# A change to a kernel

A Trainium2 kernel in Tile for eight cores. Each change is traced through the code before it is run; then its result is given, and at the end why.

## The inputs

From the reference program:

~~~python
D_MODEL = 1024
BATCH = 1
SEQ = 512
DEPTH = 1
MIX_W = 1024
CONV_K = 3
CONV_GROUPS = 8
N_HEADS = 16
HEAD_DIM = 64
N_KV = 4
HPG = N_HEADS // N_KV
KV_W = N_KV * HEAD_DIM
L_CMP = 32
STRIDE_CMP = 16
CMP_HIDDEN = 128
L_SEL = 64
N_SEL_BLOCKS = 16
WINDOW = 512
Q_BLOCK = 16
CHUNK = 128
GM_GROUPS = 8
GM_GW = MIX_W // GM_GROUPS
N_BRANCH = 3
EPS = 1e-6
NEG = -1e30
A_OFF = 0
A_COLS = 4 * MIX_W
B_OFF = A_OFF + A_COLS
B_COLS = 2 * MIX_W + 6 * KV_W + 3 * N_HEADS
C_OFF = B_OFF + B_COLS
C_COLS = 3 * MIX_W
G_OFF = C_OFF + C_COLS
G_COLS = N_BRANCH * D_MODEL
IN_COLS = G_OFF + G_COLS
kernel_name = "hybrid_conv_nsa_gmlp_gated_block"
_first_inputs = setup_float32
_narrow_inputs = setup_float32
~~~

The reference program's inputs, by name, type and shape, before any split over the cores:

~~~text
x: bfloat16 [1, 512, 1024]
c: bfloat16 [1, 1024]
g_pre: bfloat16 [1, 1024]
g_post: bfloat16 [1, 1024]
w_ada: bfloat16 [1, 1024, 3072]
b_ada: bfloat16 [1, 3072]
w_in: bfloat16 [1, 1024, 13872]
conv_w: bfloat16 [1, 3, 1024]
conv_b: bfloat16 [1, 1024]
pos_ck: bfloat16 [1, 32, 64]
w_ck1: bfloat16 [1, 2048, 128]
w_ck2: bfloat16 [1, 128, 64]
pos_cv: bfloat16 [1, 32, 64]
w_cv1: bfloat16 [1, 2048, 128]
w_cv2: bfloat16 [1, 128, 64]
ln_g: bfloat16 [1, 1024]
ln_b: bfloat16 [1, 1024]
w_s: bfloat16 [1, 8, 128, 128]
b_s: bfloat16 [1, 8, 128]
w_br: bfloat16 [1, 3, 1024, 1024]
w_out: bfloat16 [1, 1024, 1024]
~~~

## The kernel

This version passes the check below. Lines that stand in the diff are not repeated here, as marked.

~~~python
import numpy as np
from contextlib import ExitStack
from concourse import mybir
import concourse.bass as bass
AF = mybir.ActivationFunctionType
ALU = mybir.AluOpType
AX = mybir.AxisListType
BF = mybir.dt.bfloat16
F32 = mybir.dt.float32
ET = mybir.EngineType
G8 = [list(range(8))]
BIG = 1e30
EPS = 1e-6
def input_shard_spec():
    r8 = ("core_a", "core_b", "hbm")
    return {
        "c": (None, r8),
        "w_ada": (None, r8, None),
        "w_ck1": (None, None, "hbm"),
        "w_cv1": (None, None, "hbm"),
        "conv_w": (None, None, r8),
        "conv_b": (None, r8),
        "ln_g": (None, r8),
        "ln_b": (None, r8),
        "w_s": (None, r8, None, None),
        "b_s": (None, r8, None),
        "w_br": (None, None, None, r8),
    }
def kernel(tc, ins, outs):
    nc = tc.nc
    slopes = np.zeros((8, 128, 2), np.float32)
    for r in range(8):
        for h in range(2):
            slopes[r, :, h] = -(np.float32(2.0) ** np.float32(-8.0 * (2 * r + h + 1) / 16))
    slopes_d = nc.inline_tensor(slopes.reshape(8 * 128, 2), name="alibi_slopes")
    with ExitStack() as es:
        body(tc, nc, es, ins, outs, slopes_d)
def body(tc, nc, es, ins, outs, slopes_d):
    PE, V, S, G, SP = nc.tensor, nc.vector, nc.scalar, nc.gpsimd, nc.sync
    P = es.enter_context(tc.sbuf_pool(name="const", bufs=1))
    T = es.enter_context(tc.sbuf_pool(name="tmp", bufs=2))
    PP = es.enter_context(tc.psum_pool(name="pp", bufs=3))
    PS = es.enter_context(tc.psum_pool(name="psc", bufs=2))
    PT = es.enter_context(tc.psum_pool(name="ptr", bufs=2))
    PO = es.enter_context(tc.psum_pool(name="po", bufs=1))
    es.enter_context(tc.manual_schedule(engines={ET.PE, ET.Activation, ET.DVE, ET.SP}))
    def bank():
        return PP.tile([128, 512], F32, name="proj", tag="proj")
    def sb(shape, dtype, name):
        return P.tile(shape, dtype, name=name)
    wi = ins["w_in"][0].rearrange("(k p) c -> p k c", p=128)
    x2 = sb([64, 1024], BF, "x2")
    cT = sb([128, 1], BF, "cT")
    rows = sb([40, 128], BF, "rows")
    chr_ = sb([6, 128], BF, "chr_")
    slp = sb([128, 2], F32, "slp")
    wada = sb([128, 3072], BF, "wada")
    SP.dma_start(out=wada[:, 0:2048], in_=ins["w_ada"][0, :, 0:2048])
    SP.dma_start(out=cT[:], in_=ins["c"][0].rearrange("(p o) -> p o", o=1))
    apid = S.partition_id()
    S.dma_start(out=x2[:], in_=ins["x"][0, bass.ds(apid * 64, 64), :])
    vpid = V.partition_id()
    dum = sb([128, 2], F32, "dum")
    V.memset(dum[:], 0.0)
    S.activation(dum[:, 1:2], dum[:, 0:1], AF.Gelu_apprx_tanh)
    SP.dma_start(out=rows[0:24, :], in_=ins["b_ada"][0].rearrange("(j p) -> j p", p=128))
    SP.dma_start(out=rows[24:32, :], in_=ins["g_pre"][0].rearrange("(j p) -> j p", p=128))
    SP.dma_start(out=rows[32:40, :], in_=ins["g_post"][0].rearrange("(j p) -> j p", p=128))
    pid = SP.partition_id()
    g = pid // 2
    def wpart(t, c0, cols, off, dyn):
        return SP.dma_start(out=t[:, :, c0:c0 + cols], in_=wi[:, :, bass.ds(dyn + off, cols)])
    def wblock(off, name):
# ... lines 74 to 82 stand in the diff
    G.memset(ones[:], 1.0)
    ident = sb([128, 128], BF, "ident")
    G.affine_select(out=ident[:], in_=ones[:], pattern=[[-1, 128]], base=0, channel_multiplier=1, compare_op=ALU.is_equal, fill=0.0)
    mhalf = sb([128, 4], F32, "mhalf")
    G.memset(mhalf[:], -0.5)
    dmm = sb([128, 512], BF, "dmm")
    V.memset(dmm[:], 0.0)
    ss = sb([64, 2], F32, "ss")
    sqj = sb([64, 1024], BF, "sqj")
    ct2 = sb([128, 1], F32, "ct2")
    S.activation(ct2[:], cT[:], AF.Tanh, scale=0.5)
    sc_ = sb([128, 1], F32, "sc_")
    V.scalar_tensor_tensor(out=sc_[:], in0=ct2[:], scalar=1.0, in1=cT[:], op0=ALU.add, op1=ALU.mult)
    sc = sb([128, 1], BF, "sc")
    V.tensor_scalar_mul(sc[:], sc_[:], 0.5)
    S.activation(sqj[:, 0:512], x2[:, 0:512], AF.Square, accum_out=ss[:, 0:1])
    V.tensor_tensor_reduce(out=sqj[:, 512:1024], in0=x2[:, 512:1024], in1=x2[:, 512:1024], scale=1.0, scalar=1024 * EPS, op0=ALU.mult, op1=ALU.add, accum_out=ss[:, 1:2])
    pada = bank()
    for j in range(16):
        PE.matmul(pada[:, j:j + 1], wada[:, j * 128:(j + 1) * 128], sc[:], start=True, stop=True)
    adap = sb([128, 16], F32, "adap")
    rs = sb([64, 1], F32, "rs")
    V.tensor_scalar(out=rs[:], in0=ss[:, 0:1], scalar1=ss[:, 1:2], scalar2=1.0 / 1024, op0=ALU.add, op1=ALU.mult)
    adac = S.copy(adap[:], pada[:, 0:16])
    powi = G.tensor_tensor(out=rs[:], in0=rs[:], in1=mhalf[0:64, 0:1], op=ALU.pow)
    adag = sb([128, 8, 16], F32, "adag")
    prow = PT.tile([128, 1024], BF, name="prow", tag="tr")
    PE.transpose(prow[:, 0:40], rows[:], ident[0:40, 0:40])
    vecs = sb([128, 40], F32, "vecs")
    V.tensor_copy(vecs[:], prow[:, 0:40])
    def warm(n):
        for i in range(n):
            dps = PP.tile([128, 512], F32, name="dps", tag="proj")
            PE.matmul(dps[:], dmm[:, 0:128], dmm[:], start=True, stop=True)
    warm(2)
    dh = sb([64, 64], BF, "dh")
    dl = sb([64, 64], BF, "dl")
    V.tensor_scalar_mul(dh[:], ident[0:64, 0:64], rs[:])
    V.scalar_tensor_tensor(out=dl[:], in0=ident[0:64, 0:64], scalar=rs[:], in1=dh[:], op0=ALU.mult, op1=ALU.subtract)
    pxt = [PT.tile([128, 512], F32, name="pxt", tag="tr") for i in range(2)]
    for k in range(8):
        for j, d_ in enumerate((dh, dl)):
            PE.matmul(pxt[k // 4][:, (k % 4) * 64:(k % 4) * 64 + 64], x2[:, k * 128:(k + 1) * 128], d_[:], start=(j == 0), stop=(j == 1))
    ada = sb([128, 24], F32, "ada")
    Am = sb([128, 8], F32, "Am")
    hs = [sb([128, 4, 64], BF, "hs%d" % i) for i in range(2)]
    xg = [sb([128, 4, 8, 64], BF, "xg%d" % i) for i in range(2)]
    with tc.collective(replica_groups=G8, shared_outs=[adag[:], xg[0][:], xg[1][:]], sems=3) as cc:
        trig = []
        i1 = cc.remote_dma_broadcast_einops(adag[:], adap[:], remote_sem=cc.sems[0], repeat="R p f -> S p R f")
        cc.wait_inc(cc.sems[0], i1, acquire=[adag[:]])
        V.tensor_reduce(out=ada[:, 0:16], in_=adag[:].rearrange("p r j -> p j r"), axis=AX.X, op=ALU.add)
        V.tensor_tensor(out=ada[:, 0:16], in0=ada[:, 0:16], in1=vecs[:, 0:16], op=ALU.add)
        V.scalar_tensor_tensor(out=Am[:], in0=ada[:, 8:16], scalar=1.0, in1=vecs[:, 24:32], op0=ALU.add, op1=ALU.mult)
        for i in range(2):
            for k in range(4):
                src = pxt[i][:, k * 64:k * 64 + 64]
                kk = 4 * i + k
                if i:
                    S.activation(hs[i][:, k, :], src, AF.Identity, scale=Am[:, kk:kk + 1], bias=ada[:, kk:kk + 1])
                else:
                    V.tensor_scalar(out=hs[i][:, k, :], in0=src, scalar1=Am[:, kk:kk + 1], scalar2=ada[:, kk:kk + 1], op0=ALU.mult, op1=ALU.add)
            i2 = cc.remote_dma_broadcast_einops(xg[i][:], hs[i][:], remote_sem=cc.sems[1 + i], repeat="R p k t -> S p k R t")
            trig.append(cc.last_trigger)
# ... lines 147 to 176 stand in the diff
    wsn = sb([128, 128], BF, "wsn")
    SP.dma_start(out=wsn[:], in_=ins["w_s"][0, 0])
# ... lines 179 to 202 stand in the diff
    distc = sb([128, 4, 32], F32, "distc")
    rowm = sb([128, 1], F32, "rowm")
    with tc.issue_after(trig[1].ins):
        G.iota(dist[:], pattern=[[1, 512]], base=-384, channel_multiplier=-1, allow_small_or_imprecise_dtypes=True)
        G.iota(distc[:], pattern=[[128, 4], [-16, 32]], base=-31, channel_multiplier=1, allow_small_or_imprecise_dtypes=True)
        G.memset(rowm[:], 1.0)
        G.affine_select(out=rowm[:], in_=rowm[:], pattern=[[0, 1]], base=-31, channel_multiplier=1, compare_op=ALU.is_ge, fill=0.0)
        swp = sb([128, 128], BF, "swp")
        G.tensor_copy(swp[:, 0:64], ident[:, 64:128])
        G.tensor_copy(swp[:, 64:128], ident[:, 0:64])
        for h in range(2):
            G.tensor_scalar(out=Tc[:, h], in0=distc[:], scalar1=slp[:, h:h + 1], scalar2=-1.0, op0=ALU.mult, op1=ALU.mult)
            G.affine_select(out=Tc[:, h], in_=Tc[:, h], pattern=[[128, 4], [-16, 32]], base=-31, channel_multiplier=1, compare_op=ALU.is_ge, fill=BIG)
        for h in range(2):
            G.tensor_scalar(out=Tb[:, h, :], in0=dist[:], scalar1=slp[:, h:h + 1], scalar2=None, op0=ALU.mult)
            G.affine_select(out=Tb[:, h, :], in_=Tb[:, h, :], pattern=[[-1, 512]], base=384, channel_multiplier=1, compare_op=ALU.is_ge, fill=BIG)
        G.memset(Tc[:, :, :, 31:32], BIG)
        onesb = sb([128, 128], BF, "onesb")
        G.memset(onesb[:], 1.0)
    def mmT(ps, w, ks=range(8)):
        for n in ks:
            PE.matmul(ps[:], w[:, n, :], hTk[n], start=(n == 0), stop=(n == 7))
    def projT(w):
# ... lines 226 to 231 stand in the diff
    ps = projT(wkk)
    S.copy(ka[:], ps[:])
    ps = projT(wq)
    pk2 = bank()
    PE.matmul(pk2[:], swp[:], ka[:], start=True, stop=True)
    S.mul(qT[:], ps[:], -0.125)
    V.tensor_copy(kb_[:], pk2[:])
    kx = {1: (ka, kb_), 2: (kb_, ka)}
    vnat = sb([128, 4, 128], BF, "vnat")
    gth = sb([128, 4, 6], F32, "gth")
    gco = sb([128, 4, 6], F32, "gco")
    for tt in range(4):
        ps = bank()
        for k in range(8):
            PE.matmul(ps[:, 0:134], hTk[k][:, tt * 128:(tt + 1) * 128], wn[:, k, :], start=(k == 0), stop=(k == 7))
        V.tensor_copy(vnat[:, tt, :], ps[:, 0:128])
        S.activation(gth[:, tt, :], ps[:, 128:134], AF.Tanh, scale=0.5)
    V.tensor_scalar(out=gco[:], in0=gth[:], scalar1=1.0, scalar2=0.25, op0=ALU.add, op1=ALU.mult)
# ... lines 250 to 319 stand in the diff
    sCv = sC[:].rearrange("p h q j -> p (h q) j")
    mC = sb([128, 8], F32, "mC")
    pCf = sb([128, 8, 32], F32, "pCf")
    lc = sb([128, 2, 4], F32, "lc")
# ... lines 324 to 333 stand in the diff
        for rp in range(4):
# ... lines 335 to 344 stand in the diff
            for h in range(2):
                rr = slice(64 * h, 64 * h + 64)
# ... lines 347 to 352 stand in the diff
        S.activation(pCf[:].rearrange("p a j -> p (a j)"), sCv.rearrange("p a j -> p (a j)"), AF.Exp, scale=-1.0)
    def cmp_weights():
        V.tensor_reduce(out=lcv, in_=pCf[:], axis=AX.X, op=ALU.add)
        V.reciprocal(lcv, lcv)
# ... lines 357 to 393 stand in the diff
            (r,) = cc.sems
            inc = cc.remote_dma_broadcast_einops(dst[:], src, remote_sem=r, repeat="R p f -> S p R f")
            cc.wait_inc(r, inc, acquire=[dst[:]])
            lasttrig.append(cc.last_trigger)
        return dst
    yg = {}
    lasttrig = []
    def post_b(ps):
        V.tensor_tensor(out=yAT[:], in0=ps[:], in1=cv[:], op=ALU.mult)
        yg[0] = allgather(yAT[:], "yAg", "a")
    def post_g(i):
# ... lines 405 to 411 stand in the diff
    gv_ = gco[:].rearrange("p q (h b) -> p q h b", b=3)
    po = PO.tile([128, 512], F32, name="po", tag="po")
    yBT = sb([128, 512], BF, "yBT")
    U = {}
    def scores(u):
        qt, b = units[u]
        L = (qt + 1) * 128
        sp = []
        for h in range(2):
            rr = slice(64 * h, 64 * h + 64)
            s_ = PS.tile([128, 512], F32, name="s_", tag="sc")
            PE.matmul(s_[:, 0:L], qT[rr, qt * 128:(qt + 1) * 128], kx[b][h][rr, 0:L], start=True, stop=True)
            sp.append(s_)
        st = [T.tile([128, 512], F32, name="st%d" % h) for h in range(2)]
        mn = T.tile([128, 2], F32, name="mn", bufs=3)
        for h in range(2):
            V.tensor_tensor_reduce(out=st[h][:, 0:L], in0=sp[h][:, 0:L], in1=Tb[:, h, 512 - L:512], scale=1.0, scalar=3.0e38,
                                   op0=ALU.add, op1=ALU.min, accum_out=mn[:, h:h + 1])
        U[u] = dict(st=st, mn=mn)
    def exps(u):
        qt, b = units[u]
        L = (qt + 1) * 128
        pe = [T.tile([128, 512], BF, name="pe%d" % h) for h in range(2)]
        for h in range(2):
            S.activation(pe[h][:, 0:L], U[u]["st"][h][:, 0:L], AF.Exp, scale=-1.0, bias=U[u]["mn"][:, h:h + 1], accum_out=lsum[:, qt, h * 3 + b:h * 3 + b + 1])
        U[u]["pe"] = pe
    def coefs(u):
        qt, b = units[u]
        cf = T.tile([128, 2], F32, name="cf", bufs=3)
        V.reciprocal(cf[:], lv[:, qt, :, b])
# ... lines 442 to 448 stand in the diff
        L = (qt + 1) * 128
        pts = [T.tile([128, 512], BF, name="pts%d" % h) for h in range(2)]
        for h in range(2):
            ptp = PT.tile([128, 512], F32, name="ptp", tag="tr")
            for kb in range(qt + 1):
                PE.matmul(ptp[:, kb * 128:(kb + 1) * 128], U[u]["pe"][h][:, kb * 128:(kb + 1) * 128], U[u]["dg"][:, h, :], start=True, stop=True)
            if h == 1 and qt >= 2:
                V.tensor_copy(pts[h][:, 0:L], ptp[:, 0:L])
            else:
                S.copy(pts[h][:, 0:L], ptp[:, 0:L])
        U[u]["pts"] = pts
    def pvs(u):
        qt, b = units[u]
        qs = slice(qt * 128, (qt + 1) * 128)
        for kb in range(qt + 1):
            for h in range(2):
                PE.matmul(po[64 * h:64 * h + 64, qs], vnat[:, kb, (b - 1) * 64:b * 64], U[u]["pts"][h][:, kb * 128:(kb + 1) * 128],
                          start=(b == 1 and kb == 0), stop=False, skip_group_check=True)
    wmT = sb([128, 128], BF, "wmT")
    mv = sb([128, 4, 2], F32, "mv")
    rsd = sb([128, 4], F32, "rsd")
    vn = sb([128, 4, 128], BF, "vn")
    Rb = sb([128, 128], F32, "Rb")
    yCT = sb([128, 512], BF, "yCT")
    spt = sb([128, 4, 128], F32, "spt")
    def c_prep():
        pws = PT.tile([128, 1024], BF, name="pws", tag="tr")
        PE.transpose(pws[:, 0:128], wsn[:], ident[:])
        S.copy(wmT[:], pws[:, 0:128])
        G.affine_select(out=wmT[:], in_=wmT[:], pattern=[[1, 128]], base=0, channel_multiplier=-1, compare_op=ALU.is_ge, fill=0.0)
    def c_norm():
        bc = sb([128, 4, 8, 6], F32, "bc")
        G.tensor_copy(bc[:], bsg[:].rearrange("p r (t s) -> p t r s", t=4))
        for tt in range(4):
            V.bn_aggr(mv[:, tt, :], bc[:, tt].rearrange("p r s -> p (r s)"))
        V.tensor_scalar(out=rsd[:], in0=mv[:, :, 1], scalar1=EPS, scalar2=None, op0=ALU.add)
        G.tensor_tensor(out=rsd[:], in0=rsd[:], in1=mhalf[:], op=ALU.pow)
    def c_vn():
        for tt in range(4):
            V.tensor_scalar(out=vn[:, tt, :], in0=gv[:, tt, :], scalar1=mv[:, tt, 0:1], scalar2=rsd[:, tt:tt + 1], op0=ALU.subtract, op1=ALU.mult)
    def c_spatial():
        prs = bank()
        PE.matmul(prs[:, 0:128], onesb[:], wmT[:], start=True, stop=True)
        psp = bank()
        for tt in range(4):
            PE.matmul(psp[:, tt * 128:(tt + 1) * 128], vn[:, tt, :], wmT[:], start=True, stop=True)
        V.scalar_tensor_tensor(out=Rb[:], in0=prs[:, 0:128], scalar=chf[:, 5:6], in1=bsb[:], op0=ALU.mult, op1=ALU.add)
        V.tensor_scalar_mul(Rb[:], Rb[:], 0.5)
        V.scalar_tensor_tensor(out=spt[:], in0=psp[:].rearrange("p (a f) -> p a f", a=4), scalar=chh[:, 4:5], in1=Rb[:].unsqueeze(1).to_broadcast([128, 4, 128]), op0=ALU.mult, op1=ALU.add)
        V.tensor_tensor(out=yCT[:], in0=spt[:].rearrange("p a f -> p (a f)"), in1=gu[:], op=ALU.mult)
        yg[2] = allgather(yCT[:], "yCg", "c")
    ggb = sb([128, 256], F32, "ggb")
    gg = sb([128, 8], F32, "gg")
    gh = sb([128, 8], BF, "gh")
    gl_ = sb([128, 8], BF, "gl_")
    gd = [sb([128, 8, 128], BF, "gd%d" % i) for i in range(2)]
    self4 = sb([128, 128], F32, "self4")
    with tc.issue_after(trig[1].ins):
        for q in range(4):
            G.tensor_tensor(out=self4[:, 32 * q:32 * q + 32], in0=ident[:, 0:32], in1=ident[:, 32:64], op=ALU.add)
            for j in (2, 3):
                G.tensor_tensor(out=self4[:, 32 * q:32 * q + 32], in0=self4[:, 32 * q:32 * q + 32], in1=ident[:, 32 * j:32 * j + 32], op=ALU.add)
    adap2 = sb([128, 8], F32, "adap2")
    adag2 = sb([128, 8, 8], F32, "adag2")
    def gate_sums():
        pa = bank()
        for j in range(8):
            PE.matmul(pa[:, j:j + 1], wada[:, 2048 + j * 128:2048 + (j + 1) * 128], sc[:], start=True, stop=True)
        S.copy(adap2[:], pa[:, 0:8])
        with tc.collective(replica_groups=G8, shared_outs=[adag2[:]], sems=1, stream="g") as cc:
            (r,) = cc.sems
            inc = cc.remote_dma_broadcast_einops(adag2[:], adap2[:], remote_sem=r, repeat="R p f -> S p R f")
            cc.wait_inc(r, inc, acquire=[adag2[:]])
    def gate_vec():
        V.tensor_reduce(out=gg[:], in_=adag2[:].rearrange("p r j -> p j r"), axis=AX.X, op=ALU.add)
        V.tensor_tensor(out=gg[:], in0=gg[:], in1=vecs[:, 16:24], op=ALU.add)
        V.tensor_tensor(out=gg[:], in0=gg[:], in1=vecs[:, 32:40], op=ALU.mult)
        G.tensor_copy(gh[:], gg[:])
        G.tensor_tensor(out=gl_[:], in0=gg[:], in1=gh[:], op=ALU.subtract)
        for i, v_ in enumerate((gh, gl_)):
            G.tensor_tensor(out=gd[i][:], in0=ident[:].unsqueeze(1).to_broadcast([128, 8, 128]), in1=v_[:].unsqueeze(2).to_broadcast([128, 8, 128]), op=ALU.mult)
    def gate_rows():
        pg = bank()
        for i in range(2):
            for q in range(4):
                PE.matmul(pg[32 * q:32 * q + 32, 0:256], onesb[:, 0:32], gd[i][:, 2 * q:2 * q + 2, :].rearrange("p a j -> p (a j)"),
                          start=(i == 0), stop=(i == 1), tile_position=(0, 32 * q), skip_group_check=True)
        S.copy(ggb[:], pg[:, 0:256])
    def seq(*fs):
        def f():
# ... lines 539 to 548 stand in the diff
        for j, i in ((0, 0), (1, 2)):
            for k in range(8):
                PE.matmul(ps[:, 256 * j:256 * j + 256], wbr[i][:, k, :], yg[i][:, k, 256 * h:256 * h + 256], start=(k == 0), stop=(k == 7))
        tm = sb([128, 512], F32, "tmac%d" % h)
        V.scalar_tensor_tensor(out=tm[:], in0=gtl[:, h, 0:2, :].rearrange("p a t -> p (a t)"), scalar=1.0, in1=ps[:], op0=ALU.add, op1=ALU.mult)
# ... lines 554 to 593 stand in the diff
        for k in range(8):
            PE.matmul(ps[:, 0:256], wbr[1][:, k, :], yg["b%d" % h][:, k, :], start=(k == 0), stop=(k == 7))
        tb = sb([128, 256], F32, "tb%d" % h)
        V.scalar_tensor_tensor(out=tb[:], in0=gtl[:, h, 2, :], scalar=1.0, in1=ps[:, 0:256], op0=ALU.add, op1=ALU.mult)
        mb = sb([128, 256], BF, "mb%d" % h)
        V.tensor_tensor(out=mb[:], in0=mg[h][:], in1=tb[:], op=ALU.add)
        mT[h] = sb([128, 8, 32], BF, "mT%d" % h)
        with tc.collective(replica_groups=G8, shared_outs=[mT[h][:]], sems=1, stream="m%d" % h) as cc:
            (r,) = cc.sems
            inc = cc.remote_dma_broadcast_einops(mT[h][:], mb[:].rearrange("p (s t) -> p s t", s=8), remote_sem=r, rearrange="R p S f -> S p R f")
            cc.wait_inc(r, inc, acquire=[mT[h][:]])
    fb = {}
    def outproj(h):
        pout = bank()
        for k in range(8):
            for q in range(4):
                PE.matmul(pout[32 * q:32 * q + 32, 0:256], mT[h][:, k, :], wo[:, k, 256 * q:256 * q + 256], start=(k == 0), stop=(k == 7),
                          tile_position=(0, 32 * q), skip_group_check=True)
        s2 = sb([128, 1], F32, "s2%d" % h)
        sqo = sb([128, 256], BF, "sqo%d" % h)
        S.activation(sqo[:], pout[:, 0:256], AF.Square, scale=0.5, accum_out=s2[:])
        ps2 = PS.tile([128, 512], F32, name="ps2", tag="sc")
        PE.matmul(ps2[:, 0:1], self4[:], s2[:], start=True, stop=True)
        r2 = sb([128, 1], F32, "r2%d" % h)
        V.tensor_scalar(out=r2[:], in0=ps2[:, 0:1], scalar1=1.0 / 1024, scalar2=EPS, op0=ALU.mult, op1=ALU.add)
        G.tensor_tensor(out=r2[:], in0=r2[:], in1=mhalf[:, 0:1], op=ALU.pow)
        pg2 = sb([128, 256], F32, "pg2%d" % h)
        V.scalar_tensor_tensor(out=pg2[:], in0=pout[:, 0:256], scalar=0.5, in1=ggb[:], op0=ALU.mult, op1=ALU.mult)
        fob = sb([128, 256], BF, "fob%d" % h)
        V.scalar_tensor_tensor(out=fob[:], in0=pg2[:], scalar=r2[:], in1=xr[h][:], op0=ALU.mult, op1=ALU.add)
        fg = sb([128, 8, 256], BF, "fg%d" % h)
        with tc.collective(replica_groups=G8, shared_outs=[fg[:]], sems=1, stream="f%d" % h) as cc:
            (r,) = cc.sems
            inc = cc.remote_dma_broadcast_einops(fg[:], fob[:], remote_sem=r, repeat="R p f -> S p R f")
            cc.wait_inc(r, inc, acquire=[fg[:]])
        fb[h] = fg
    def store(h):
        o = outs[0][0].rearrange("(h r t) c -> h t r c", h=2, t=32)[h]
        for q, e in ((0, SP), (1, S), (2, SP), (3, S)):
            e.dma_start(out=o[:, :, 256 * q:256 * q + 256], in_=fb[h][32 * q:32 * q + 32, :, :])
    branch_b(1)
    branch_ac(0)
    branch_b(0)
    outproj(1)
    outproj(0)
    store(1)
    store(0)
~~~

## The check

Each version is built for the chip and then run in the instruction-level simulator with its race detector on. The run must end, and the outputs must be finite and agree with the reference within bounds. A version can fail by a data race, a semaphore race, a deadlock, NaN or inf, wrong values, a read of memory that it has not written, or a refusal by the build. The simulator fills memory that was never written with NaN and refuses most reads of bytes that still belong to an earlier tile. Tile gives a tile its slot at its first write; tiles of one tag take their slots in the order in which the code first writes them, while other ready work may be reordered; a deadlock over slots is found when the kernel is built. The race detector takes semaphore waits and drains, with what follows from them, as order. Queue order serves between TensorE's matmuls and transposes, except in the row-tile case below; on another engine it does not order a compute instruction's write after an earlier compute instruction's read, whatever the distance. It also counts as data races, when nothing orders them, two engines on one PSUM bank and 32-partition quadrant, reads included; two matmuls from different row tiles of one tiling mode into one bank and quadrant; and two Pool instructions in which different Q7 cores both read or both write the same 16 partitions, the cores being counted from each operand's start partition. A wait on an engine's compute instruction covers its earlier compute instructions. Most reads of SBUF or PSUM bytes last written under another tensor's name are refused, padding included.

## Change 1, to the kernel above

~~~diff
--- before.py
+++ after.py
@@ -74,9 +74,7 @@
         t = sb([128, 8, 128], BF, name)
         wpart(t, 0, 128, off, pid * 128)
         return t
-    wkk = sb([128, 8, 128], BF, "wkk")
-    wpart(wkk, 0, 64, 5632, g * 64)
-    wpart(wkk, 64, 64, 6144, g * 64)
+    wCu = wblock(7728, "wCu")
     def after(d, dep, why):
         tc.add_manual_dep(d.ins, dep.ins.name, mybir.DependencyInfo(mybir.DependencyClass.Sync, mybir.DependencyReason.DATA), reason=why)
     ones = sb([128, 128], F32, "ones")
@@ -147,30 +145,33 @@
             cc.wait_inc(cc.sems[1 + i], i2, acquire=[xg[i][:]])
     warm(5)
     hTk = [xg[k // 4][:, k % 4].rearrange("p r t -> p (r t)") for k in range(8)]
-    wq = sb([128, 8, 128], BF, "wq")
-    after(wpart(wq, 0, 128, 4096, pid * 128), adac, "ada exchange first")
+    wCv = sb([128, 8, 128], BF, "wCv")
+    after(wpart(wCv, 0, 128, 8752, pid * 128), adac, "ada exchange first")
+    wkk = sb([128, 8, 128], BF, "wkk")
+    after(wpart(wkk, 0, 64, 5632, g * 64), trig[0], "x exchange first")
+    wpart(wkk, 64, 64, 6144, g * 64)
+    SP.dma_start(out=slp[:], in_=slopes_d[bass.ds(pid * 128, 128), :])
+    wq = wblock(4096, "wq")
     wn = sb([128, 8, 134], BF, "wn")
-    after(wpart(wn, 0, 64, 5888, g * 64), trig[0], "x exchange first")
+    wpart(wn, 0, 64, 5888, g * 64)
     wpart(wn, 64, 64, 6400, g * 64)
     wpart(wn, 128, 6, 7680, pid * 6)
-    SP.dma_start(out=slp[:], in_=slopes_d[bass.ds(pid * 128, 128), :])
     wcv = sb([128, 8, 128], BF, "wcv")
     wpart(wcv, 0, 64, 5120, g * 64)
     wpart(wcv, 64, 64, 5376, g * 64)
     posr = sb([32, 128], BF, "posr")
     SP.dma_start(out=posr[:, 0:64], in_=ins["pos_ck"][0])
     SP.dma_start(out=posr[:, 64:128], in_=ins["pos_cv"][0])
-    wCv = wblock(8752, "wCv")
+    wCz = wblock(9776, "wCz")
     w1 = sb([128, 32, 64], BF, "w1")
     for j, n in ((0, "w_ck1"), (1, "w_cv1")):
         SP.dma_start(out=w1[64 * j:64 * j + 64, :, :], in_=ins[n][0].rearrange("(l d) h -> d l h", d=64))
-    wCu = wblock(7728, "wCu")
+    wz = wblock(6656, "wz")
     w2 = sb([128, 2, 128], BF, "w2")
     for a in range(2):
         SP.dma_start(out=w2[0:64, :, 64 * a:64 * a + 64], in_=ins["w_ck2"][0].rearrange("(s p) d -> p s d", p=64))
     SP.dma_start(out=w2[64:128, :, 0:64], in_=ins["w_cv2"][0].rearrange("(s p) d -> p s d", p=64))
-    wCz = wblock(9776, "wCz")
-    wz = wblock(6656, "wz")
+    SP.dma_start(out=wada[:, 2048:3072], in_=ins["w_ada"][0, :, 2048:3072])
     SP.dma_start(out=chr_[0:3, :], in_=ins["conv_w"][0])
     for j, n in ((3, "conv_b"), (4, "ln_g"), (5, "ln_b")):
         SP.dma_start(out=chr_[j:j + 1, :], in_=ins[n][0:1, :])
@@ -179,24 +180,24 @@
     bsb = sb([128, 128], BF, "bsb")
     SP.dma_start(out=bsb[:], in_=ins["b_s"][0, 0:1, :].to_broadcast([128, 128]))
     wA = {i: wblock(1024 * i, "wA%d" % i) for i in (1, 2, 3, 0)}
-    SP.dma_start(out=wada[:, 2048:3072], in_=ins["w_ada"][0, :, 2048:3072])
     wG = [wblock(10800 + 1024 * i, "wG%d" % i) for i in range(3)]
     wbr = {}
     for i in (0, 2, 1):
         wbr[i] = sb([128, 8, 128], BF, "wbr%d" % i)
         SP.dma_start(out=wbr[i][:], in_=ins["w_br"][0, i].rearrange("(k p) d -> p k d", p=128))
     xr = [sb([128, 256], BF, "xr%d" % h) for h in range(2)]
+    for h in (1, 0):
+        for q in range(4):
+            SP.dma_start(out=xr[h][32 * q:32 * q + 32, :], in_=ins["x"][0, bass.ds(pid * 32 + 256 * h, 32), 256 * q:256 * q + 256])
     wo = sb([128, 8, 1024], BF, "wo")
+    wov = ins["w_out"][0].rearrange("(k p) d -> p k d", p=128)
+    for q in range(2):
+        SP.dma_start(out=wo[:, 2 * q:2 * q + 2, :], in_=wov[:, 2 * q:2 * q + 2, :])
     def late_loads(dep):
-        for h in (1, 0):
-            for q in range(4):
-                d = SP.dma_start(out=xr[h][32 * q:32 * q + 32, :], in_=ins["x"][0, bass.ds(pid * 32 + 256 * h, 32), 256 * q:256 * q + 256])
-                if dep is not None:
-                    after(d, dep, "exchange first")
-                    dep = None
-            if h:
-                for q in range(4):
-                    SP.dma_start(out=wo[:, 2 * q:2 * q + 2, :], in_=ins["w_out"][0].rearrange("(k p) d -> p k d", p=128)[:, 2 * q:2 * q + 2, :])
+        for q in (2, 3):
+            d = SP.dma_start(out=wo[:, 2 * q:2 * q + 2, :], in_=wov[:, 2 * q:2 * q + 2, :])
+            if q == 2:
+                after(d, dep, "exchange first")
     Tb = sb([128, 2, 512], F32, "Tb")
     Tc = sb([128, 2, 4, 32], F32, "Tc")
     dist = P.tile([128, 512], F32, name="dist", tag="dist_tz")
@@ -226,6 +227,23 @@
         ps = bank()
         mmT(ps, w)
         return ps
+    ps = projT(wCu)
+    gu = sb([128, 512], F32, "gu")
+    S.activation(gu[:], ps[:], AF.Gelu_apprx_tanh)
+    psv = bank()
+    for tt in range(4):
+        for k in range(8):
+            PE.matmul(psv[:, tt * 128:(tt + 1) * 128], hTk[k][:, tt * 128:(tt + 1) * 128], wCv[:, k, :], start=(k == 0), stop=(k == 7))
+    gv = sb([128, 4, 128], F32, "gv")
+    S.activation(gv[:].rearrange("p a c -> p (a c)"), psv[:], AF.Gelu_apprx_tanh)
+    bst = sb([128, 24], F32, "bst")
+    for tt in range(4):
+        V.bn_stats(bst[:, tt * 6:tt * 6 + 6], gv[:, tt, :])
+    bsg = sb([128, 8, 24], F32, "bsg")
+    with tc.collective(replica_groups=G8, shared_outs=[bsg[:]], sems=1, stream="st") as cc:
+        (r,) = cc.sems
+        inc = cc.remote_dma_broadcast_einops(bsg[:], bst[:], remote_sem=r, repeat="R p f -> S p R f")
+        cc.wait_inc(r, inc, acquire=[bsg[:]])
     ka = sb([128, 512], BF, "ka")
     kb_ = sb([128, 512], BF, "kb_")
     qT = sb([128, 512], BF, "qT")
@@ -250,70 +268,13 @@
     gc0 = gco[:, 0, :].rearrange("p (h b) -> p h b", b=3)[:, :, 0]
     V.tensor_scalar_mul(gc0, gc0, rowm[:])
     kv = sb([128, 544], BF, "kv")
-    pposT = PT.tile([128, 1024], BF, name="pposT", tag="tr")
-    PE.transpose(pposT[:, 0:32], posr[:], ident[0:32, 0:32])
-    S.copy(kv[:, 0:16], pposT[:, 0:16])
-    S.copy(kv[:, 528:544], pposT[:, 16:32])
-    ps = projT(wcv)
-    V.tensor_copy(kv[:, 16:528], ps[:])
     kvv = kv[:].rearrange("p (j b) -> p b j", b=16)
-    psv = bank()
-    for tt in range(4):
-        for k in range(8):
-            PE.matmul(psv[:, tt * 128:(tt + 1) * 128], hTk[k][:, tt * 128:(tt + 1) * 128], wCv[:, k, :], start=(k == 0), stop=(k == 7))
-    gv = sb([128, 4, 128], F32, "gv")
-    S.activation(gv[:].rearrange("p a c -> p (a c)"), psv[:], AF.Gelu_apprx_tanh)
-    bst = sb([128, 24], F32, "bst")
-    for tt in range(4):
-        V.bn_stats(bst[:, tt * 6:tt * 6 + 6], gv[:, tt, :])
-    bsg = sb([128, 8, 24], F32, "bsg")
-    with tc.collective(replica_groups=G8, shared_outs=[bsg[:]], sems=1, stream="st") as cc:
-        (r,) = cc.sems
-        inc = cc.remote_dma_broadcast_einops(bsg[:], bst[:], remote_sem=r, repeat="R p f -> S p R f")
-        cc.wait_inc(r, inc, acquire=[bsg[:]])
-    ph = PO.tile([128, 512], F32, name="ph", tag="po")
-    for l in range(32):
-        a, b = l // 16, l % 16
-        for j in range(2):
-            rr = slice(64 * j, 64 * j + 64)
-            kw_ = dict(skip_group_check=True, tile_position=(64 * j, 64 * j))
-            c0 = 64 * a
-            PE.matmul(ph[rr, c0:c0 + 32], w1[rr, l, :], kvv[rr, b, 2 * a:2 * a + 32], start=(b == 0), stop=(b == 15), **kw_)
-    ps = projT(wCu)
-    gu = sb([128, 512], F32, "gu")
     hp = sb([128, 96], F32, "hp")
     hc = sb([128, 31], F32, "hc")
     hth = sb([128, 31], F32, "hth")
     hkv = sb([128, 32], BF, "hkv")
-    V.memset(hkv[:], 0.0)
-    V.tensor_copy(hp[:].rearrange("p (a f) -> p a f", f=32)[:, 0:3:2, :], ph[:, 0:128].rearrange("p (a f) -> p a f", f=64)[:, :, 0:32])
-    V.tensor_scalar(out=hc[:], in0=hp[:, 1:32], scalar1=hp[:, 0:1], scalar2=hp[:, 95:96], op0=ALU.add, op1=ALU.add)
-    V.tensor_tensor(out=hc[:], in0=hc[:], in1=hp[:, 64:95], op=ALU.add)
-    S.activation(hth[:], hc[:], AF.Tanh, scale=0.5)
-    V.scalar_tensor_tensor(out=hkv[:, 0:31], in0=hth[:], scalar=1.0, in1=hc[:], op0=ALU.add, op1=ALU.mult)
     hkg = sb([128, 8, 32], BF, "hkg")
-    with tc.collective(replica_groups=G8, shared_outs=[hkg[:]], sems=1, stream="h") as cc:
-        (r,) = cc.sems
-        inc = cc.remote_dma_broadcast_einops(hkg[:], hkv[:], remote_sem=r, repeat="R p f -> S p R f")
-        cc.wait_inc(r, inc, acquire=[hkg[:]])
-    S.activation(gu[:], ps[:], AF.Gelu_apprx_tanh)
-    tzc = P.tile([128, 512], F32, name="tzc", tag="dist_tz")
-    ps = projT(wCz)
-    S.activation(tzc[:], ps[:], AF.Tanh, scale=0.5)
-    V.scalar_tensor_tensor(out=tzc[:], in0=tzc[:], scalar=1.0, in1=ps[:], op0=ALU.add, op1=ALU.mult)
-    G.tensor_tensor(out=gu[:], in0=gu[:], in1=tzc[:], op=ALU.mult)
-    tzb = sb([128, 512], F32, "tzb")
-    szT = sb([128, 512], F32, "szT")
-    def post_zb(ps):
-        S.activation(tzb[:], ps[:], AF.Tanh, scale=0.5)
-        V.scalar_tensor_tensor(out=szT[:], in0=tzb[:], scalar=1.0, in1=ps[:], op0=ALU.add, op1=ALU.mult)
-    chf = sb([128, 6], F32, "chf")
-    chh = sb([128, 6], F32, "chh")
-    def vec_prep():
-        pch = PT.tile([128, 1024], BF, name="pch", tag="tr")
-        PE.transpose(pch[:, 0:6], chr_[:], ident[0:6, 0:6])
-        V.tensor_copy(chf[:], pch[:, 0:6])
-        V.tensor_scalar_mul(chh[:], chf[:], 0.5)
+    hsel = sb([128, 2, 32], BF, "hsel")
     kcm = sb([128, 32], BF, "kcm")
     vcm = sb([128, 64], BF, "vcm")
     sC = sb([128, 2, 4, 32], F32, "sC")
@@ -324,10 +285,55 @@
     lcv = lc[:].rearrange("p h q -> p (h q)")
     pC = sb([128, 2, 128], BF, "pC")
     PTc = sb([128, 2, 128], BF, "PTc")
-    ph_ = {}
+    oc = sb([128, 512], F32, "oc")
+    tzb = sb([128, 512], F32, "tzb")
+    szT = sb([128, 512], F32, "szT")
+    chf = sb([128, 6], F32, "chf")
+    chh = sb([128, 6], F32, "chh")
+    cdg = sb([128, 3, 128], BF, "cdg")
+    tzc = P.tile([128, 512], F32, name="tzc", tag="dist_tz")
+    cg = sb([128, 512], F32, "cg")
+    yc = sb([128, 514], BF, "yc")
+    with tc.issue_after(trig[1].ins):
+        G.memset(yc[:, 0:2], 0.0)
+        G.memset(hkv[:], 0.0)
+    cv = sb([128, 512], F32, "cv")
+    tz = sb([128, 512], F32, "tz")
+    yAT = sb([128, 512], BF, "yAT")
+    gtl = sb([128, 2, 3, 256], F32, "gtl")
+    GI = {0: 0, 2: 1, 1: 2}
+    keep = {}
+    def pos_prep():
+        pposT = PT.tile([128, 1024], BF, name="pposT", tag="tr")
+        PE.transpose(pposT[:, 0:32], posr[:], ident[0:32, 0:32])
+        S.copy(kv[:, 0:16], pposT[:, 0:16])
+        S.copy(kv[:, 528:544], pposT[:, 16:32])
+    def post_kcvc(ps):
+        S.copy(kv[:, 16:528], ps[:])
+    def compress():
+        ph = bank()
+        for l in range(32):
+            a, b = l // 16, l % 16
+            for j in range(2):
+                rr = slice(64 * j, 64 * j + 64)
+                PE.matmul(ph[rr, 64 * a:64 * a + 32], w1[rr, l, :], kvv[rr, b, 2 * a:2 * a + 32], start=(b == 0), stop=(b == 15),
+                          skip_group_check=True, tile_position=(64 * j, 64 * j))
+        keep["ph"] = ph
+    def compress_act():
+        ph = keep["ph"]
+        V.tensor_copy(hp[:].rearrange("p (a f) -> p a f", f=32)[:, 0:3:2, :], ph[:, 0:128].rearrange("p (a f) -> p a f", f=64)[:, :, 0:32])
+        V.tensor_scalar(out=hc[:], in0=hp[:, 1:32], scalar1=hp[:, 0:1], scalar2=hp[:, 95:96], op0=ALU.add, op1=ALU.add)
+        V.tensor_tensor(out=hc[:], in0=hc[:], in1=hp[:, 64:95], op=ALU.add)
+        S.activation(hth[:], hc[:], AF.Tanh, scale=0.5)
+    def compress_send():
+        V.scalar_tensor_tensor(out=hkv[:, 0:31], in0=hth[:], scalar=1.0, in1=hc[:], op0=ALU.add, op1=ALU.mult)
+        with tc.collective(replica_groups=G8, shared_outs=[hkg[:]], sems=1, stream="h") as cc:
+            (r,) = cc.sems
+            inc = cc.remote_dma_broadcast_einops(hkg[:], hkv[:], remote_sem=r, repeat="R p f -> S p R f")
+            cc.wait_inc(r, inc, acquire=[hkg[:]])
+    def compress_sel():
+        V.tensor_copy(hsel[:], hkg[:, bass.ds((vpid // 2) * 2, 2), :])
     def compress2():
-        hsel = sb([128, 2, 32], BF, "hsel")
-        V.tensor_copy(hsel[:], hkg[:, bass.ds((vpid // 2) * 2, 2), :])
         pk = bank()
         for s_ in range(2):
             PE.matmul(pk[:, 0:32], w2[0:64, s_, :], hsel[0:64, s_, :], start=(s_ == 0), stop=(s_ == 1), skip_group_check=True)
@@ -335,10 +341,8 @@
             for s_ in range(2):
                 PE.matmul(pk[32 * rp:32 * rp + 32, 64:128], hsel[64:128, s_, :], w2[64:128, s_, 0:64], start=(s_ == 0), stop=(s_ == 1),
                           tile_position=(64, 32 * rp), skip_group_check=True)
-        ph_[1] = pk
-    def compress2_act():
-        S.mul(kcm[:], ph_[1][:, 0:32], 0.5)
-        S.mul(vcm[:], ph_[1][:, 64:128], 0.5)
+        S.mul(kcm[:], pk[:, 0:32], 0.5)
+        S.mul(vcm[:], pk[:, 64:128], 0.5)
     def cmp_scores():
         pcs = [PT.tile([128, 512], F32, name="pc", tag="tr") for h in range(2)]
         for qt in range(4):
@@ -347,6 +351,7 @@
                 PE.matmul(pcs[h][:, qt * 32:qt * 32 + 32], qT[rr, qt * 128:(qt + 1) * 128], kcm[rr, :], start=True, stop=True)
         for h in range(2):
             V.tensor_tensor(out=sC[:, h].rearrange("p q j -> p (q j)"), in0=pcs[h][:, 0:128], in1=Tc[:, h].rearrange("p q j -> p (q j)"), op=ALU.add)
+    def cmp_soft():
         V.tensor_reduce(out=mC[:], in_=sCv, axis=AX.X, op=ALU.min)
         V.tensor_tensor(out=sCv, in0=sCv, in1=mC[:].unsqueeze(2).to_broadcast([128, 8, 32]), op=ALU.subtract)
     def cmp_exp():
@@ -357,37 +362,50 @@
         V.tensor_tensor(out=lc[:], in0=lc[:], in1=gco[:].rearrange("p q (h b) -> p b h q", b=3)[:, 0], op=ALU.mult)
         G.tensor_tensor(out=pC[:].rearrange("p h (q j) -> p (h q) j", j=32), in0=pCf[:], in1=lcv.unsqueeze(2).to_broadcast([128, 8, 32]), op=ALU.mult)
     def cmp_transposes():
-        ptc = PT.tile([128, 1024], BF, name="ptc", tag="tr")
-        for h in range(2):
-            PE.transpose(ptc[:, h * 128:(h + 1) * 128], pC[:, h, :], ident[:])
-        V.tensor_copy(PTc[:].rearrange("p h f -> p (h f)"), ptc[:, 0:256])
-    def cmp_out(qt):
-        qs = slice(qt * 128, (qt + 1) * 128)
-        for h in range(2):
-            PE.matmul(po[64 * h:64 * h + 64, qs], vcm[32 * qt:32 * qt + 32, :], PTc[32 * qt:32 * qt + 32, h, :],
-                      start=False, stop=True, tile_position=(32 * qt, 64 * h), skip_group_check=True)
-        V.tensor_tensor(out=yBT[:, qs], in0=po[:, qs], in1=szT[:, qs], op=ALU.mult)
-    cg = sb([128, 512], BF, "cg")
-    yc = sb([128, 514], F32, "yc")
-    with tc.issue_after(trig[1].ins):
-        G.memset(yc[:, 0:2], 0.0)
-    cv = sb([128, 512], F32, "cv")
-    tz = sb([128, 512], F32, "tz")
-    yAT = sb([128, 512], BF, "yAT")
-    gtl = sb([128, 2, 3, 256], F32, "gtl")
-    GI = {0: 0, 2: 1, 1: 2}
+        ptcb = PT.tile([128, 1024], BF, name="ptc", tag="tr")
+        for h in range(2):
+            PE.transpose(ptcb[:, h * 128:(h + 1) * 128], pC[:, h, :], ident[:])
+        S.copy(PTc[:].rearrange("p h f -> p (h f)"), ptcb[:, 0:256])
+    def cmp_out():
+        pc = bank()
+        for qt in range(4):
+            for h in range(2):
+                PE.matmul(pc[64 * h:64 * h + 64, qt * 128:(qt + 1) * 128], vcm[32 * qt:32 * qt + 32, :], PTc[32 * qt:32 * qt + 32, h, :],
+                          start=True, stop=True, tile_position=(32 * qt, 64 * h), skip_group_check=True)
+        S.copy(oc[:], pc[:])
+    yB32 = sb([128, 512], F32, "yB32")
+    def yb_finish(t):
+        hs_ = slice(256 * t, 256 * t + 256)
+        V.tensor_tensor(out=yB32[:, hs_], in0=po[:, hs_], in1=oc[:, hs_], op=ALU.add)
+        V.tensor_tensor(out=yBT[:, hs_], in0=yB32[:, hs_], in1=szT[:, hs_], op=ALU.mult)
+        yg["b%d" % t] = allgather(yBT[:, hs_], "yBg%d" % t, "b%d" % t)
+    def vec_prep():
+        pch = PT.tile([128, 1024], BF, name="pch", tag="tr")
+        PE.transpose(pch[:, 0:6], chr_[:], ident[0:6, 0:6])
+        S.copy(chf[:], pch[:, 0:6])
+        G.tensor_scalar(out=chh[:], in0=chf[:], scalar1=0.5, scalar2=None, op0=ALU.mult)
+        for j in range(3):
+            G.tensor_scalar(out=cdg[:, j, :], in0=ident[:], scalar1=chh[:, j:j + 1], scalar2=None, op0=ALU.mult)
+    def post_cz(ps):
+        S.activation(tzc[:], ps[:], AF.Tanh, scale=0.5)
+        V.scalar_tensor_tensor(out=tzc[:], in0=tzc[:], scalar=1.0, in1=ps[:], op0=ALU.add, op1=ALU.mult)
+        G.tensor_tensor(out=gu[:], in0=gu[:], in1=tzc[:], op=ALU.mult)
+    def post_zb(ps):
+        S.activation(tzb[:], ps[:], AF.Tanh, scale=0.5)
+        V.scalar_tensor_tensor(out=szT[:], in0=tzb[:], scalar=1.0, in1=ps[:], op0=ALU.add, op1=ALU.mult)
     def post_cg(ps):
         S.copy(cg[:], ps[:])
     def post_xin(ps):
         V.tensor_tensor(out=yc[:, 2:514], in0=ps[:], in1=cg[:], op=ALU.mult)
-        S.activation(cv[:], yc[:, 2:514], AF.Identity, scale=chh[:, 2:3], bias=chh[:, 3:4])
-        V.scalar_tensor_tensor(out=cv[:], in0=yc[:, 1:513], scalar=chh[:, 1:2], in1=cv[:], op0=ALU.mult, op1=ALU.add)
-        G.tensor_scalar(out=tz[:], in0=yc[:, 0:512], scalar1=chh[:, 0:1], scalar2=None, op0=ALU.mult)
-        G.tensor_tensor(out=cv[:], in0=cv[:], in1=tz[:], op=ALU.add)
+    def conv():
+        pcv = bank()
+        for j in range(3):
+            PE.matmul(pcv[:], cdg[:, j, :], yc[:, j:j + 512], start=(j == 0), stop=(j == 2))
+        keep["pcv"] = pcv
     def post_z(ps):
-        S.activation(tzb[:], ps[:], AF.Tanh, scale=0.5)
-        V.scalar_tensor_tensor(out=tzb[:], in0=tzb[:], scalar=1.0, in1=ps[:], op0=ALU.add, op1=ALU.mult)
-        G.tensor_tensor(out=cv[:], in0=cv[:], in1=tzb[:], op=ALU.mult)
+        S.activation(tz[:], ps[:], AF.Tanh, scale=0.5)
+        V.scalar_tensor_tensor(out=tz[:], in0=tz[:], scalar=1.0, in1=ps[:], op0=ALU.add, op1=ALU.mult)
+        V.scalar_tensor_tensor(out=cv[:], in0=keep["pcv"][:], scalar=chh[:, 3:4], in1=tz[:], op0=ALU.add, op1=ALU.mult)
     def allgather(src, name, stream):
         dst = sb([128, 8, src.shape[1]], BF, name)
         with tc.collective(replica_groups=G8, shared_outs=[dst[:]], sems=1, stream=stream) as cc:
@@ -405,7 +423,7 @@
         def f(ps):
             S.activation(gtl[:, :, GI[i], :], ps[:].rearrange("p (h t) -> p h t", h=2), AF.Tanh, scale=0.5)
         return f
-    fill = [(wz, post_zb), (wA[1], post_cg), (wA[2], post_xin), (wA[3], post_z), (wA[0], post_b)] + [(wG[i], post_g(i)) for i in range(3)]
+    fill = [(wcv, post_kcvc), (wCz, post_cz), (wz, post_zb), (wA[1], post_cg), (wA[2], post_xin), (wA[3], post_z), (wA[0], post_b)] + [(wG[i], post_g(i)) for i in range(3)]
     units = [(qt, b) for qt in (3, 2, 1, 0) for b in (1, 2)]
     lsum = sb([128, 4, 6], F32, "lsum")
     lv = lsum[:].rearrange("p q (h b) -> p q h b", b=3)
@@ -442,7 +460,7 @@
         V.tensor_tensor(out=cf[:], in0=cf[:], in1=gv_[:, qt, :, b], op=ALU.mult)
         dg = T.tile([128, 2, 128], BF, name="dg", bufs=3)
         for h in range(2):
-            V.tensor_scalar_mul(dg[:, h, :], ident[:], cf[:, h:h + 1])
+            G.tensor_scalar(out=dg[:, h, :], in0=ident[:], scalar1=cf[:, h:h + 1], scalar2=None, op0=ALU.mult)
         U[u]["dg"] = dg
     def transp(u):
         qt, b = units[u]
@@ -539,10 +557,6 @@
             for x in fs:
                 x()
         return f
-    def yb1():
-        cmp_out(3)
-        cmp_out(2)
-        yg["b1"] = allgather(yBT[:, 256:512], "yBg1", "b1")
     mg = {}
     def branch_ac(h):
         ps = bank()
@@ -554,40 +568,46 @@
         ta = sb([128, 256], F32, "ta%d" % h)
         V.tensor_tensor(out=ta[:], in0=tm[:, 0:256], in1=tm[:, 256:512], op=ALU.add)
         mg[h] = ta
-    early = {1: compress2_act, 2: cmp_exp, 3: seq(cmp_weights, c_norm), 4: c_vn, 7: gate_vec}
-    mid = {0: seq(vec_prep, compress2), 1: seq(cmp_scores, c_prep), 4: gate_sums, 5: c_spatial}
-    late = {3: cmp_transposes, 4: yb1}
+    lead = {4: compress_sel}
+    early = {2: compress_act, 3: c_vn, 5: cmp_soft, 7: cmp_weights}
+    mid = {0: pos_prep, 1: seq(vec_prep, gate_sums), 2: seq(c_prep, c_norm), 4: compress2, 5: conv, 8: gate_rows}
+    end = {2: compress_send, 4: gate_vec, 6: cmp_exp}
+    late = {1: compress, 4: seq(cmp_scores, c_spatial), 7: cmp_transposes, 8: cmp_out}
     pend = None
-    for i in range(9):
+    nf = len(fill)
+    for i in range(nf):
+        if i in lead:
+            lead[i]()
         if i < 8:
             scores(i)
-            pf = bank()
-            mmT(pf, fill[i][0], range(0, 4))
+        if 0 < i < 9:
+            transp(i - 1)
+        pf = bank()
+        mmT(pf, fill[i][0], range(0, 4))
         if i in early:
             early[i]()
         if pend is not None:
             pend[0](pend[1])
         if i < 8:
             exps(i)
-        if i > 0:
-            transp(i - 1)
         if i in mid:
             mid[i]()
+        if 0 < i < 9:
+            pvs(i - 1)
+        mmT(pf, fill[i][0], range(4, 8))
         if i < 8:
-            mmT(pf, fill[i][0], range(4, 8))
             coefs(i)
-            pend = (fill[i][1], pf)
-        else:
-            gate_rows()
-            branch_ac(1)
-        if i > 0:
-            pvs(i - 1)
+        if i in end:
+            end[i]()
         if i in late:
             late[i]()
-    late_loads(lasttrig[-1])
-    cmp_out(1)
-    cmp_out(0)
-    yg["b0"] = allgather(yBT[:, 0:256], "yBg0", "b0")
+        pend = (fill[i][1], pf)
+        if i == 8:
+            yb_finish(1)
+            yb_finish(0)
+            late_loads(lasttrig[-1])
+    pend[0](pend[1])
+    branch_ac(1)
     mT = {}
     def branch_b(h):
         ps = bank()
~~~

### Trace

1. The diff, hunk by hunk.
   - Loads: `wCu` takes the early place of `wkk`. `wCv`, `wkk`, `slp`, `wq`, `wCz`, `wz`, the last third of `wada`, `xr` and half of `wo` move in SP order. `late_loads` keeps two `wo` pieces.
   - Branch C: the `wCu` and `wCv` projections, `bn_stats` and the "st" collective move to the front. They use tag "proj".
   - Compression: it splits into `pos_prep`, `post_kcvc`, `compress`, `compress_act`, `compress_send`, `compress_sel` and `compress2`. `ph` moves from tag "po" to "proj".
   - `cmp_scores` splits off `cmp_soft`. `cmp_transposes` evacuates on ScalarE.
   - `cmp_out` no longer adds into `po`. It writes all four query tiles into a new bank `pc` and copies it to the new `oc`. `yb_finish` adds `oc` to `po` through the new `yB32`.
   - Conv: `cg` becomes F32 and `yc` BF. The taps become three matmuls with `cdg` into bank `pcv`.
   - `fill` grows from 8 to 10 entries. `dg` moves to GpSimd. The loop and its hook tables are rewritten.

2. Loads. Does any load wait on something that needs it? `after(wpart(wkk, ...), trig[0], ...)` holds SP until the x exchange triggers. That exchange needs `x2`, `Am` and `hs`, whose loads all come earlier in SP order. `wCv` waits on `adac`, which needs the first 2048 columns of `wada`, and those are loaded first. `wada[:, 2048:3072]` is read in `gate_sums` at i=1 and loaded before the loop with no wait on a later event. `late_loads(lasttrig[-1])` names the "b0" trigger, and only `outproj` reads those pieces. This closes.

3. "proj" slots, 3 buffers. Is there a point in program order with four live banks?
   - i=0: `pf0` only.
   - i=1: `pf0` and `pf1`. `post_kcvc` frees `pf0`, then `pa` comes and is copied out, then `ph`. Live at the end: `pf1` and `ph`.
   - i=2: `pf2` makes three. `compress_act` frees `ph` and `post_cz` frees `pf1`.
   - i=4: `pf3` is posted, then `pk` comes and goes. In `late[4]`, `prs` and `psp` with `pf4` make three.
   - i=5: `pf5` and `pcv`. At i=6 `pf6` makes three, then `post_z` frees `pf5` and `pcv`.
   - i=8: `pf8` with `pg`, and later `pf8` with `pc`.
   - i=9: `pf8` and `pf9`.
   
   Three is never exceeded, so program order is itself a legal execution.

4. Loop indices. `fill` has ten entries, so i runs 0..9. `scores(i)` runs for 0..7, while `transp(i - 1)` and `pvs(i - 1)` run for i=1..8, covering units 0..7. The last post is the `pend[0](pend[1])` after the loop, before `branch_ac(1)` reads `gtl`. `post_b` runs at i=7 and sets `yg[0]`. `c_spatial` at i=4 sets `yg[2]`. All names exist before use.

5. Compression data. `kv[:, 0:16]` and `kv[:, 528:544]` are written at mid[0], and columns 16..527 at i=1 by `post_kcvc`. `compress` reads them in late[1]. `hkv` is zeroed by GpSimd, and VectorE then writes columns 0..30 at end[2]. `hkg` is acquired there, and `compress_sel` reads it at lead[4]. In `ph`, row tile 64j writes partitions 64j..64j+63, so the two row tiles lie in different quadrants. This closes.

6. Convolution. `yc[:, 0:2]` is zeroed and `yc[:, 2:514]` is written by `post_xin` at i=5, before mid[5] runs `conv`. Tap j reads columns j to j+511, at most 513. Both operands are bf16. `cdg` carries 0.5 times the weight, and `(pcv + chh[:, 3:4]) * tz` adds half the bias before the gate, as before. `pcv` is the only PSUM tensor input of that instruction. GpSimd touches only SBUF in `chh`, `cdg` and `dg`. This closes.

7. `po` without its old closing matmul. Does `stop=False` everywhere lose data? The Trainium skill's PSUM page says `last_mm` has no observable effect. Each query tile starts at b=1, kb=0, with h=0 and h=1 in different quadrants. Its b=2 unit follows before the next start, so no open sum loses its bits. `yb_finish` reads after pvs(7). This closes on the data.

8. `cmp_out` at late[8]. For qt=0..3 and h=0,1 it issues
   `PE.matmul(pc[64 * h:64 * h + 64, qt * 128:(qt + 1) * 128], vcm[32 * qt:32 * qt + 32, :], PTc[32 * qt:32 * qt + 32, h, :], start=True, stop=True, tile_position=(32 * qt, 64 * h), ...)`.
   - First trip, qt=0: h=0 is tile (0, 0), writing partitions 0..63, columns 0..127. h=1 is tile (0, 64), writing partitions 64..127.
   - qt=1: h=0 is tile (32, 0), writing partitions 0..63, columns 128..255.
   - Last, qt=3: tiles (96, 0) and (96, 64), columns 384..511.
   
   `pc` is one [128, 512] F32 tile, 2048 bytes per partition, which is exactly one bank. So row tiles 0, 32, 64 and 96 all write quadrants 0 and 1 of that bank for h=0, and quadrants 2 and 3 for h=1. Every matmul has K=32 and M=64, so the tiling mode is the same.

9. Is anything placed between those writes to order them? The removed form had `V.tensor_tensor(out=yBT[:, qs], in0=po[:, qs], ...)` after each query tile. VectorE waited for that row tile's matmuls, and the next row tile's write into the same bank had to wait for VectorE. The new form evacuates once, by `S.copy(oc[:], pc[:])` after the loop. `vcm` and `PTc` are both complete before the first matmul, so no later matmul has a new producer to wait for.

10. Do disjoint columns or queue order rescue it? The Trainium skill's PSUM page says different row tiles cannot access one bank at the same time and that software must order them. It reports a measured collision for row tiles in one bank and quadrant, or silently wrong sums at one or two columns. The check excepts row tiles from TensorE queue order. Tile gives two TensorE instructions queue order only, which is named as insufficient across row tiles. Distinct columns do not help, since the rule goes by bank and quadrant. The suspicion stands.

11. Other row-tile users. `cmp_scores` gives each h its own `pcs` tile, and `scores` its own `s_`. `gate_rows` and `outproj` use row position 0 only. `compress2` writes `pk[:, 0:32]` with 64 rows by 128 columns, then 64 by 32 at row 64. That is a change of tiling mode, and its matmuls are the same as before the edit. No second fault is found here.

12. Weighing. Slots, load order, index ranges, conv arithmetic and the exchange data all close. The one fault is in `cmp_out`: four row tiles of one mode write one bank and quadrant with no wait between them. It follows from the instruction stream rather than from a chance schedule, and nothing earlier stops the build or the run. The forecast is a data race of the PSUM bank kind, reported at the `pc` matmuls of qt=0 and qt=1.

Verdict before the run: it fails with a data race (chance of passing: 6 in 100).

### Result

The version failed with a data race.

~~~text
concourse.bass_interp.WorkerRaceCondition: Worker process crashed during simulation: 1 (exit code 1), 2 (exit code 1), 3 (exit code 1), 4 (exit code 1), 5 (exit code 1), 6 (exit code 1), 7 (exit code 1), 8 (exit code 1)
Worker 1 raised bass_rust.PsumBankConflict: PSUM bank conflict (core 0): PE WRITE(proj_1112) and the earlier PE WRITE(proj_1112) both use PSUM bank 1, partitions 0-31, and nothing orders them: the earlier instruction is PE instruction #818 and engine PE is only synchronized with PE instructions through #780. PSUM collision: two Tensor Engine matmuls from different row tiles (stationary operands at SBUF partitions 0 and 32, tiling mode 32x64) write the same PSUM bank quadrant (partitions 0-63 and 0-63) without ordering. The PE array runs different row tiles of one tiling mode concurrently; on t [cut]
Prior Instruction I-1113 :  PE Matmult wait:S[Activation_88]>=60 out=[dt.float32@proj_1112_set:[[512, 64], [1, 128]]] in=[dt.bfloat16@PTc_492_set:[[256, 32], [1, 128]], dt.bfloat16@vcm_486_set:[[64, 32], [1, 64]]] start_tensor_calc=True stop_tensor_calc=True tile_size=(32, 64) tile_position=(0, 0) ldweights=False  layer=timed_kernel
Current Instruction I-1115 :  PE Matmult out=[dt.float32@proj_1112_set+128:[[512, 64], [1, 128]]] in=[dt.bfloat16@PTc_492_set+8192:[[256, 32], [1, 128]], dt.bfloat16@vcm_486_set+2048:[[64, 32], [1, 64]]] start_tensor_calc=True stop_tensor_calc=True tile_size=(32, 64) tile_position=(32, 0) ldweights=False  layer=timed_kernel
Prior Instruction Traceback:
File "kernel.py", line 37, in kernel
body(tc, nc, es, ins, outs, slopes_d)
File "kernel.py", line 603, in body
late[i]()
File "kernel.py", line 373, in cmp_out
PE.matmul(pc[64 * h:64 * h + 64, qt * 128:(qt + 1) * 128], vcm[32 * qt:32 * qt + 32, :], PTc[32 * qt:32 * qt + 3
~~~

## Trying a fix

Steps 8 to 10 found this. The message's I-1113 and I-1115 are the h=0 matmuls of qt=0 and qt=1, row tiles 0 and 32 of mode 32x64, both on partitions 0-63 of `proj_1112`, which is `pc`. PE is synchronized only through #780, short of #818.

~~~diff
--- before.py
+++ after.py
@@ -373,5 +373,5 @@
                 PE.matmul(pc[64 * h:64 * h + 64, qt * 128:(qt + 1) * 128], vcm[32 * qt:32 * qt + 32, :], PTc[32 * qt:32 * qt + 32, h, :],
                           start=True, stop=True, tile_position=(32 * qt, 64 * h), skip_group_check=True)
-        S.copy(oc[:], pc[:])
+            S.copy(oc[:, qt * 128:(qt + 1) * 128], pc[:, qt * 128:(qt + 1) * 128])
     yB32 = sb([128, 512], F32, "yB32")
     def yb_finish(t):
~~~

Each ScalarE copy waits for both matmuls of its query tile. The next row tile writes the same bank, so Tile makes it wait for that copy, as the removed VectorE reads did. All of `oc` is still written before `yb_finish`, and the bank and SBUF counts stay the same. ScalarE holds nothing earlier that needs a later matmul, so no deadlock is expected. The remaining risk is a fault behind this one, in `yb_finish` or the tail. Chance of passing: 86 in 100.

The patched version passed the check.

The run confirms that the four partial copies order the row tiles and that no second fault showed in the simulator; the patched version was not run on a chip. The patch cures the fault, since the next query tile's matmuls now wait for a ScalarE read of the bank. It gives up the single evacuation after the loop, and any overlap between row tiles.

## Why change 1 failed

The rule, in the check and the Trainium skill's PSUM page: TensorE queue order does not order different row tiles of one tiling mode writing one bank and quadrant. Before the change, the VectorE read of `po` after each query tile protected these lines. A chip would be harmed too: that page reports error 1004, or silently wrong sums at one or two columns, for such writes; these are 128 columns wide.

The trace in hindsight. The forecast was right. Steps 8 to 10 decided it: the tile positions, the single bank, the lost VectorE read between query tiles.

Step 2 is false in one detail: the loads behind the x exchange are not all in SP order, since `S.dma_start(out=x2[:], ...)` puts the load of `x2` on ScalarE's queue. That load waits for nothing on SP, so the step's conclusion holds.

Step 11's comparison of `compress2` rests on matmuls that the change leaves as they were. The patched version keeps them and passes, which settles that doubt for the check. It also bears out the slot, conv and `po` closures of steps 3, 6 and 7 there.

To carry over. When matmuls of one tiling mode at different row tile positions are gathered into one PSUM bank and quadrant with a single evacuation at the end, check whether a removed per-tile read by another engine was what ordered their writes; disjoint columns and TensorE queue order do not.
